# A change to a kernel

A Trainium2 kernel in Tile. Each change is traced through the code before it is run; then its result is given, and at the end why.

## The inputs

From the reference program:

~~~python
D_MODEL = 1024
BATCH = 1
SEQ = 1024
DEPTH = 1
CTX_LEN = 256
GRID_W = 64
EPS = 1e-6
SSD_EXPAND = 2
D_INNER = SSD_EXPAND * D_MODEL
HEAD_DIM = 64
N_HEADS = D_INNER // HEAD_DIM
N_GROUPS = 8
HEADS_PER_GROUP = N_HEADS // N_GROUPS
D_STATE = 128
D_CONV = 5
CHUNK = 128
DT_MIN = 1e-3
DT_MAX = 1e-1
GS = N_GROUPS * D_STATE
CONV_DIM = D_INNER + 2 * GS
FFT_WIDTH = D_MODEL
FFT_GROUPS = 8
FFT_GROUP_DIM = FFT_WIDTH // FFT_GROUPS
N_BRANCH = 2
DT_START = CONV_DIM
Z_START = DT_START + 2 * N_HEADS
FFT_START = Z_START + D_INNER
GATE_START = FFT_START + FFT_WIDTH
IN_WIDTH = GATE_START + N_BRANCH * D_MODEL
SSD_IN_WIDTH = Z_START
D_FF = 256 * ((8 * D_MODEL + 3 * 256 - 1) // (3 * 256))
kernel_name = 'hybrid_ssd_fourier_dit_block'
_first_inputs = setup_inputs
_narrow_inputs = setup_inputs
~~~

The reference program's inputs, by name, type and shape:

~~~text
x: float32 [1, 1024, 1024]
c: float32 [1, 1024]
ctx: float32 [1, 256, 1024]
c_ctx: float32 [1024]
w_ada: float32 [1, 1024, 6144]
b_ada: float32 [1, 6144]
norm1_g: float32 [1, 1024]
w_in: float32 [1, 1024, 9280]
conv_w: float32 [1, 5, 4096]
conv_b: float32 [1, 4096]
dt_bias: float32 [1, 2, 32]
a_log: float32 [1, 2, 32]
d_skip: float32 [1, 32]
ssd_norm_g: float32 [1, 2048]
w_ssd_out: float32 [1, 2048, 1024]
w_fft_out: float32 [1, 1024, 1024]
w_o: float32 [1, 1024, 1024]
norm2_g: float32 [1, 1024]
w_ffn_in: float32 [1, 1024, 5632]
w_ffn_out: float32 [1, 2816, 1024]
final_g: float32 [1024]
~~~

## The kernel

This version passes the check below. Parts that the changes do not touch are left out, as marked.

~~~python
import math
from contextlib import ExitStack
import numpy as np
import concourse.bass as bass
import concourse.tile as tile
from concourse import mybir
F32 = mybir.dt.float32
F32R = mybir.dt.float32r
AF = mybir.ActivationFunctionType
ALU = mybir.AluOpType
PSUM = bass.MemoryType.PSUM
P = 128
D = 1024
KT = D // P
L = 1024
LC = 256
NT = L // P
NTA = (L + LC) // P
NG = 8
HPG = 4
# ... lines 21 to 33 left out
def tables():
# ... lines 35 to 50 left out
    def stage_c(blk, sign):
# ... lines 52 to 56 left out
        for j, (r, c) in enumerate(outs):
# ... lines 58 to 68 left out
    tri_f = np.triu(np.ones((128, 128)))
    tri_b = np.tril(np.ones((128, 128)))
    e127 = np.zeros((128, 128))
    e127[127] = 1
    e0 = np.zeros((128, 128))
    e0[0] = 1
    c32 = lambda a: np.ascontiguousarray(a.astype(np.float32))
    return dict(
        t_four=c32(np.concatenate([stage_a, stage_b, cp0, cp1, cq0, cq1], axis=1)),
        t_misc=c32(np.concatenate([np.eye(128), tri_f, tri_b, e127, e0, np.ones((128, 128))], axis=1)),
    )
def layout(x, c, ctx, c_ctx, w_ada, b_ada, norm1_g, w_in, conv_w, conv_b, dt_bias, a_log,
# ... lines 81 to 86 left out
    out["xN"] = cc(x[0].reshape(NT, P, D))
# ... lines 88 to 92 left out
    out["rows"] = cc(np.concatenate([dt_bias[0].reshape(-1), a_log[0].reshape(-1), d_skip[0].reshape(-1)])[None, :])
# ... lines 94 to 103 left out
    out["wgate"] = kblk(wi[:, 7232:], P).reshape(16, P, 1024)
# ... lines 105 to 110 left out
    sel = [wf[:, k1], wf[:, neg[k1]], wf[:, k3], wf[:, neg[k3]]]
    sel = [s.reshape(4, P, 8, P).transpose(2, 1, 0, 3).reshape(8, P, 512) for s in sel]
    out["wfft"] = cc(np.stack([np.concatenate([sel[0], sel[2]], axis=2),
                               np.concatenate([sel[1], sel[3]], axis=2)], axis=1))
# ... lines 115 to 124 left out
def _build(nc, tc, h, o, hook, stop, es):
# ... lines 126 to 133 left out
    s_x = [scratch(f"s_x{g}", [P, 2, NTA, P]) for g in range(NG)]
    s_bt = [scratch(f"s_bt{g}", [P, NTA, P]) for g in range(NG)]
    s_bT = [scratch(f"s_bT{g}", [P, L]) for g in range(NG)]
    s_cT = [scratch(f"s_cT{g}", [P, L]) for g in range(NG)]
    s_a = scratch("s_a", [NG, NT, 2, HPG, P])
    s_gate = [scratch(f"s_gate{j}", [P, L]) for j in range(16)]
    s_y = [scratch(f"s_y{j}", [P, L]) for j in range(16)]
    s_u = [scratch(f"s_u{j}", [P, NT, 256]) for j in range(4)]
    s_xn = [scratch(f"s_xn{j}", [P, D]) for j in range(NT)]
    s_s = [scratch(f"s_s{j}", [P, L]) for j in range(NFF)]
    s_g = [scratch(f"s_g{j}", [1, D]) for j in range(2)]
    s_dt = scratch("s_dt", [64, 1280])
    s_q = scratch("s_q", [8, P, 512])
    s_ca = [scratch(f"s_ca{i}", [NFF // 2, P, 512]) for i in range(4)]
    s_cw = [scratch(f"s_cw{i}", [NFF // 2, P, 512]) for i in range(4)]
    const = es.enter_context(pool("const"))
    misc = const.tile([P, 6, P], F32, name="misc")
    nc.sync.dma_start(out=misc, in_=h["t_misc"].rearrange("p (a b) -> p a b", b=P))
    ident, tri_f, tri_b, e127, e0, ones = [misc[:, i, :] for i in range(6)]
    vecs = const.tile([P, NV], F32, name="vecs")
    nc.sync.dma_start(out=vecs, in_=h["vecs"])
    nhalf = const.tile([P, 16], F32, name="nhalf")
    nc.vector.memset(nhalf, -0.5)
    onec = const.tile([P, 1], F32, name="onec")
    nc.vector.memset(onec, 1.0 / D)
    ada = const.tile([P, 16, 2], F32, name="ada")
    sc1 = const.tile([P, 2, KT], F32, name="sc1")
    sv = const.tile([P, 2, KT], F32, name="sv")
    ada2 = const.tile([P, 16], F32, name="ada2")
    sc2 = const.tile([P, 8], F32, name="sc2")
# ... lines 164 to 170 stand in the diff
        return wsplit(raw, cols)
    def wsplit(raw, cols=1024, eng=None):
        hi = wp.tile([P, 1024], F32R, name="whi", bufs=NHL)
        lo = wp.tile([P, 1024], F32R, name="wlo", bufs=NHL)
        nc.scalar.copy(out=hi[:, :cols], in_=raw[:, :cols])
        (eng or nc.gpsimd).tensor_tensor(out=lo[:, :cols], in0=raw[:, :cols], in1=hi[:, :cols].bitcast(F32), op=ALU.subtract)
        return hi, lo
    def mm3(ps, a, b, start, stop):
        nc.tensor.matmul(ps, lhsT=a[0], rhs=b[0], start=start, stop=False)
        nc.tensor.matmul(ps, lhsT=a[0], rhs=b[1], start=False, stop=False)
        nc.tensor.matmul(ps, lhsT=a[1], rhs=b[0], start=False, stop=stop)
    def mm3m(dsts, a, start, stop):
        for i, j in ((0, 0), (0, 1), (1, 0)):
            for ps, b in dsts:
                nc.tensor.matmul(ps, lhsT=a[i], rhs=b[j], start=start and (i, j) == (0, 0),
                                 stop=stop and (i, j) == (1, 0))
    hstack, hstack_t, right = ExitStack(), ExitStack(), ExitStack()
    hpool = hstack.enter_context(pool("hpool", "left"))
    h_hi = [hpool.tile([P, L], F32R, name=f"hhi{k}") for k in range(KT)]
    h_lo = [hpool.tile([P, L], F32R, name=f"hlo{k}") for k in range(KT)]
    dpool = right.enter_context(pool("dpool", "right"))
# ... lines 192 to 199 stand in the diff
    hcpool = phA.enter_context(pool("hcpool", "right"))
    hc_hi = [hcpool.tile([P, LC], F32R, name=f"hchi{k}") for k in range(KT)]
    hc_lo = [hcpool.tile([P, LC], F32R, name=f"hclo{k}") for k in range(KT)]
    ppm = phA.enter_context(pool("ppm", "left", space=PSUM))
    def in_ps():
        return ppm.tile([P, 512], F32, name="mm", bufs=3)
    def in_k(pss, w, k, ctx):
        sl = slice(k * P, k * P + P)
        dst = [(pss[0], (h_hi[k][:, 0:512], h_lo[k][:, 0:512])), (pss[1], (h_hi[k][:, 512:], h_lo[k][:, 512:]))]
        if ctx:
            dst.append((pss[2][:, :LC], (hc_hi[k], hc_lo[k])))
        mm3m(dst, (w[0][:, sl], w[1][:, sl]), k == 0, k == KT - 1)
    with pool("p0", "right") as p0, pool("pp0", "left", space=PSUM) as pp0:
        svt = p0.tile([P, 2 * KT], F32, name="svt")
        nc.vector.tensor_scalar(out=svt, in0=vecs[:, 0:16], scalar1=0.5, scalar2=None, op0=ALU.mult)
        th = p0.tile([P, 16], F32, name="th")
        nc.scalar.activation(out=th, in_=svt, func=AF.Tanh)
        nc.vector.scalar_tensor_tensor(out=sv.rearrange("p a b -> p (a b)"), in0=th, scalar=1.0, in1=svt,
                                       op0=ALU.add, op1=ALU.mult)
        xt = [p0.tile([P, L], F32, name=f"xt{k}") for k in range(KT)]
        ct = p0.tile([P, KT, LC], F32, name="ct")
        wa = {}
        def ada_load(hf, k):
            w = wa[(hf, k)] = p0.tile([P, 2, 512], F32, name="wa", bufs=5)
            nc.sync.dma_start(out=w, in_=h["wada1"][hf, k].rearrange("p (a b) -> p a b", a=2))
        def ada_k(hf, k):
            if (hf, k) not in wa:
                ada_load(hf, k)
            w = wa.pop((hf, k))
# ... lines 229 to 237 left out
        def sumsq(src, n, name):
            acc = p0.tile([P, n], F32, name=name)
            for k in range(KT):
                sq = acc if k == 0 else p0.tile([P, L], F32, name="sq", bufs=2)[:, :n]
                nc.scalar.activation(out=sq, in_=src(k), func=AF.Square)
                if k:
                    nc.vector.tensor_tensor(out=acc, in0=acc, in1=sq, op=ALU.add)
            return acc
# ... lines 246 to 254 left out
        def rstd_bcast(rs, t0, nt):
            dg = p0.tile([P, L], F32, name="sq", bufs=2)[:, :512].rearrange("p (a b) -> p a b", b=P)
            for t in range(nt):
                nc.vector.tensor_scalar(out=dg[:, t, :], in0=ident, scalar1=rs[:, t0 + t:t0 + t + 1], scalar2=None, op0=ALU.mult)
# ... lines 259 to 261 left out
        def ada_end(hf):
            gr = p0.tile([2, 2, 512], F32, name="gr", bufs=1)
            tp = pp0.tile([P, 512], F32, name="gtr", tag="cps", bufs=1)
            for s in (1, 0):
                nc.scalar.copy(out=gr[:, s, :], in_=gv[hf][1 - s][:2, :])
            for s in (1, 0):
                for q in range(4):
                    nc.tensor.transpose(tp[:, (4 * s + q) * 2:(4 * s + q) * 2 + 2], gr[:, s, q * P:q * P + P], ident[:2, :2])
            for s in (1, 0):
                c0 = 8 * s + 4 * hf
                nc.vector.tensor_tensor(out=ada[:, c0:c0 + 4, :], in0=tp[:, 8 * s:8 * s + 8].rearrange("p (a b) -> p a b", b=2),
                                        in1=vecs[:, V_BA + c0:V_BA + c0 + 4, None].to_broadcast([P, 4, 2]), op=ALU.add)
            ks = slice(4 * hf, 4 * hf + 4)
            nc.vector.scalar_tensor_tensor(out=sc1[:, :, ks], in0=ada[:, 8 + 4 * hf:12 + 4 * hf, :].rearrange("p k b -> p b k"), scalar=1.0,
                                           in1=vecs[:, None, V_N1 + 4 * hf:V_N1 + 4 * hf + 4].to_broadcast([P, 2, 4]),
# ... lines 277 to 281 left out
        def modulated(k):
            sc, sh = sc1[:, 0, k:k + 1], ada[:, k, 0:1]
            if k < 4:
                nc.vector.tensor_scalar(out=xt[k], in0=xt[k], scalar1=sc, scalar2=sh, op0=ALU.mult, op1=ALU.add)
                nc.scalar.copy(out=h_hi[k], in_=xt[k])
# ... lines 287 to 294 left out
            nc.scalar.activation(out=cm, in_=cm, func=AF.Identity, scale=sc1[:, 1, k:k + 1], bias=ada[:, k, 1:2])
            nc.scalar.copy(out=hc_hi[k], in_=cm)
            nc.gpsimd.tensor_tensor(out=hc_lo[k], in0=cm, in1=hc_hi[k].bitcast(F32), op=ALU.subtract)
        gv = [[pp0.tile([P, 512], F32, name="gv", bufs=2) for _ in range(2)] for _ in range(2)]
        with tc.manual_schedule(engines={mybir.EngineType.PE, mybir.EngineType.SP}):
# ... lines 300 to 310 left out
            rs = rstd(sqacc, NT)
# ... lines 312 to 343 left out
    pa = phA.enter_context(pool("pa", "right"))
    ppa = phA.enter_context(pool("ppa", "left", space=PSUM))
    def ttile():
        return tpool.tile([P, 1024], F32R, name="tq", bufs=12)
    def small(p=P, cols=512):
        return pa.tile([p, cols], F32, name="sm", tag="sm", bufs=4)
    pads = [pa.tile([P, 1286], F32, name=f"pad{i}") for i in range(2)]
# ... lines 351 to 356 left out
    for nm in ("tr", "mm"):
        ppa.tile([P, 512], F32, name=nm, bufs=2 if nm == "tr" else 3)
    nmm = [0]
    def a_ps(n):
        nmm[0] += 1
        return [ppa.tile([P, 512], F32, name="mm", bufs=3) if nmm[0] % 2 else in_ps() for _ in range(n)]
    def a_transposes(b, part):
        dst = s_x[b // 2][:, b % 2] if b < 16 else s_bt[b - 16]
        q0, nq = ((0, 4), (4, 4), (8, 2))[part]
        tp = ppa.tile([P, 4, P], F32, name="tr", bufs=2)
        for q in range(nq):
            c0 = (q0 + q) * P if q0 < 8 else 1026 + q * P
            nc.tensor.transpose(tp[:, q, :], csl[b][:, c0:c0 + P], ident)
        st = small().rearrange("p (a b) -> p a b", b=P)
        nc.scalar.copy(out=st[:, :nq, :], in_=tp[:, :nq, :])
        nc.sync.dma_start(out=dst[:, q0:q0 + nq], in_=st[:, :nq, :])
    def a_conv(b, pd):
        kind = "x" if b < 16 else ("b" if b < 24 else "c")
        n = 1024 if kind == "c" else 1282
        v = csl[b] = pa.tile([P, 1282], F32, name="cv", bufs=2)
        nc.scalar.activation(out=v[:, :n], in_=pd[:, 0:n], func=AF.Identity, scale=cwh[:, 5 * b:5 * b + 1],
# ... lines 378 to 392 left out
    def single_end(b, pss):
        pd = pads[b % 2]
        nc.scalar.copy(out=pd[:, 2:514], in_=pss[0])
        nc.scalar.copy(out=pd[:, 514:1026], in_=pss[1])
        nc.scalar.copy(out=pd[:, 1028:1284], in_=pss[2][:, :LC])
# ... lines 398 to 401 left out
    hB11, hB12, hB21, hB22 = quad(0, 0), quad(0, 1), quad(1, 0), quad(1, 1)
    hT1, hT2, hT3 = [None] * 4, [None] * 4, [None] * 4
    hT4 = hB12
    def h_combos():
        for i in range(4):
            for q in range(2):
                nc.sync.dma_start(out=s_q[2 * i + q], in_=hB12[i][q].bitcast(F32))
        for i in range(4):
            f = []
            for src in (hB11, hB12, hB21, hB22):
                t = small()
# ... lines 413 to 415 left out
            def put(src, dst, e):
                nc.scalar.copy(out=dst[0], in_=src)
# ... lines 418 to 420 left out
            tt(out=b11, in0=b12, in1=b11, op=ALU.subtract)
            tt(out=b12, in0=b22, in1=b12, op=ALU.subtract)
            tt(out=b22, in0=b22, in1=b11, op=ALU.subtract)
            tt(out=b21, in0=b21, in1=b22, op=ALU.subtract)
            hT1[i], hT2[i], hT3[i] = [put(src, tuple(t[:, 512 * q:512 * q + 512] for q in range(2)), e) for src, t, e in
                                      ((b11, ttile(), 0), (b22, ttile(), 1), (b12, ttile(), 0))]
            put(b21, hT4[i], 1)
    def prod(a, b, ps, c=None, cps=None, c0=0, first=True, last=True):
        for i in range(4):
            sl = slice(i * P, i * P + P)
            lhs = (a[0][:, sl], a[1][:, sl])
            for x, y in ((0, 0), (0, 1), (1, 0)):
                if b is not None:
                    nc.tensor.matmul(ps, lhsT=lhs[x], rhs=b[i][y], start=i == 0 and (x, y) == (0, 0), stop=i == 3 and (x, y) == (1, 0))
                if cps is not None:
                    nc.tensor.matmul(cps, lhsT=lhs[x], rhs=(hc_hi, hc_lo)[y][c0 + i], start=first and i == 0 and (x, y) == (0, 0),
                                     stop=last and i == 3 and (x, y) == (1, 0))
    def pair(src, tr, ctx, emit, late=False):
        raw = []
        for q in range(2):
            r = wp.tile([P, 1024], F32, name="wraw", bufs=NRAW)
            nc.sync.dma_start(out=r, in_=src[q])
            raw.append(r)
        tt = nc.vector.tensor_tensor
        tr = list(tr)
# ... lines 446 to 452 stand in the diff
        cps = None
        if ctx:
            cps, = a_ps(1)
        cx = (lambda j: cps[:, 256 * j:256 * j + 256]) if ctx else (lambda j: None)
        prod(halves(w0, 0), hB11, p1, cps=cx(0), c0=0, last=False)
        prod(halves(w0, 512), hB21, p2, cps=cx(0), c0=4, first=False)
        trs()
        w1 = wsplit(raw[1]) if ctx else None
        if not ctx:
            hi = wp.tile([P, 1024], F32R, name="whi", bufs=NHL)
            lo = wp.tile([P, 1024], F32R, name="wlo", bufs=NHL)
            nc.scalar.copy(out=hi[:, 512:], in_=raw[1][:, 512:])
            tt(out=lo[:, 512:], in0=raw[1][:, 512:], in1=hi[:, 512:].bitcast(F32), op=ALU.subtract)
            w1 = (hi, lo)
        a11, a12, a21, a22 = raw[0][:, :512], raw[0][:, 512:], raw[1][:, :512], raw[1][:, 512:]
        tt(out=a22, in0=a21, in1=a22, op=ALU.add)
        tt(out=a21, in0=a11, in1=a21, op=ALU.subtract)
        tt(out=a11, in0=a22, in1=a11, op=ALU.subtract)
        tt(out=a12, in0=a12, in1=a11, op=ALU.subtract)
        def fourth():
            ps, = a_ps(1)
            if ctx:
                prod(halves(w1, 0), None, None, cps=cx(1), c0=0, last=False)
            prod(halves(w1, 512), hT4, ps, cps=cx(1), c0=4, first=False)
            trs()
            return ps
        def one(w, c, b):
            ps, = a_ps(1)
            prod(halves(w, c), b, ps)
            trs()
            return ps
# ... lines 484 to 497 left out
        emit(p1, p2, p3, p4, p5, p6, p7, cps)
    def combine(c11, c12, c21, c22, p1, p2, p3, p4, p5, p6, p7):
        tt = nc.vector.tensor_tensor
        u = pa.tile([P, 512], F32, name="cu", bufs=1)
        nc.scalar.copy(out=u, in_=p1)
        tt(out=c11, in0=u, in1=p2, op=ALU.add)
        tt(out=c12, in0=u, in1=p6, op=ALU.add)
        tt(out=c21, in0=c12, in1=p7, op=ALU.add)
        tt(out=c12, in0=c12, in1=p3, op=ALU.add)
        tt(out=c22, in0=c21, in1=p5, op=ALU.add)
        tt(out=c12, in0=c12, in1=p5, op=ALU.add)
        tt(out=c21, in0=c21, in1=p4, op=ALU.add)
    def block_pair(b):
        ctx = b < 24
        def emit(p1, p2, p3, p4, p5, p6, p7, cps):
            if ctx:
                for q in range(2):
                    nc.scalar.copy(out=pads[q][:, 1028:1284], in_=cps[:, 256 * q:256 * q + 256])
            combine(pads[0][:, 2:514], pads[0][:, 514:1026], pads[1][:, 2:514], pads[1][:, 514:1026], p1, p2, p3, p4, p5, p6, p7)
            for q in range(2):
                a_conv(b + q, pads[q])
        tr = [(bb, part) for bb in (b - 2, b - 1) for part in range(3)] if b <= 24 else []
        pair([h["wxbc"][b], h["wxbc"][b + 1]], tr, ctx, emit, b == 2)
    def dt_product():
        w = wload(h["wdt"], 512)
        pss = a_ps(3)
        for k in range(KT):
            sl = slice(64 * k, 64 * k + 64)
            mm3m([(pss[0][:64], (h_hi[k][:, 0:512], h_lo[k][:, 0:512])),
                  (pss[1][:64], (h_hi[k][:, 512:], h_lo[k][:, 512:])),
                  (pss[2][:64, :LC], (hc_hi[k], hc_lo[k]))], (w[0][:, sl], w[1][:, sl]), k == 0, k == KT - 1)
        dT = pa.tile([P, 1282], F32, name="cv", bufs=2)[:64]
        nc.scalar.copy(out=dT[:, 0:512], in_=pss[0][:64])
# ... lines 531 to 613 stand in the diff
        for k in range(KT):
            sl = slice(k * P, k * P + P)
            mm3m([(pss[0], (h_hi[k][:, 0:512], h_lo[k][:, 0:512])), (pss[1], (h_hi[k][:, 512:], h_lo[k][:, 512:]))],
                 (hi[:, sl], lo[:, sl]), k == 0, k == KT - 1)
        for hf in range(2):
            g_ = pa.tile([P, 512], F32, name="cu", bufs=1)
            nc.scalar.activation(out=g_, in_=pss[hf], func=AF.Tanh, scale=0.5)
            nc.sync.dma_start(out=s_gate[j][:, 512 * hf:512 * hf + 512], in_=g_)
    dt_product()
    gate_single(15)
    pss1 = single_mm(1)
    h_combos()
    single_end(0, pss0)
# ... lines 627 to 650 stand in the diff
        wstack.close()
        return
    phB = ExitStack()
    gtp = hstack.enter_context(pool("gtp", "left"))
    ppg_ = hstack.enter_context(pool("ppg", "left", space=PSUM))
    pb = phB.enter_context(pool("pb", "right"))
    ppb = phB.enter_context(pool("ppb", "right", space=PSUM))
    GSCHED = (0, 0, 0, 0, 0, 0, 0)
    NPRE = 96 + 4 * sum(GSCHED)
    RT = 1
    ZSB, FOFF = 12, 4
    def fill_ps():
        return ppg_.tile([P, 512], F32, name="fill", bufs=3)
    zs_of = {}
    def tm_units(wi):
        w = [wload(h["wzf"][wi, kh]) for kh in range(2)]
        for t in range(NT):
            ps = fill_ps()[:, :256]
            for k in range(KT):
                hi, lo = w[k // 4]
                wsl = slice((k % 4) * 256, (k % 4) * 256 + 256)
                tsl = slice(t * P, t * P + P)
                mm3(ps, (h_hi[k][:, tsl], h_lo[k][:, tsl]), (hi[:, wsl], lo[:, wsl]), k == 0, k == KT - 1)
            if wi < NG:
                z = pb.tile([P, 256], F32, name="zs", bufs=ZSB)
                nc.scalar.activation(out=z, in_=ps, func=AF.Tanh, scale=0.5)
                nc.vector.scalar_tensor_tensor(out=z, in0=z, scalar=1.0, in1=ps, op0=ALU.add, op1=ALU.mult)
                zs_of[(wi, t)] = z
            else:
                u = pb.tile([P, 256], F32, name="ust", bufs=2)
                nc.scalar.copy(out=u, in_=ps)
                nc.sync.dma_start(out=s_u[wi - NG][:, t, :], in_=u)
            yield
    def gate_units(j):
        hi, lo = wload(h["wgate"][j])
        pss = [fill_ps() for _ in range(2)]
        for k in range(KT):
# ... lines 688 to 690 left out
            if k == KT - 1:
                for hf in range(2):
                    gt = gtp.tile([P, 512], F32, name="gt", bufs=2)
                    nc.scalar.activation(out=gt, in_=pss[hf], func=AF.Tanh, scale=0.5)
# ... lines 695 to 697 left out
    bc4 = lambda ap: ap.rearrange("p (a j) -> p a j", a=2)[:, :, :, None].to_broadcast([P, 2, 2, HD])
    v4 = lambda ap: ap.rearrange("p (a j e) -> p a j e", a=2, e=HD)
    vj = lambda ap: ap.rearrange("p (j e) -> p j e", e=HD)
    bcj = lambda ap: ap[:, :, None].to_broadcast([P, HPG, HD])
    orf = [8, 9, 0, 1, 2, 3, 4, 5, 6]
    orb = [9, 8, 7, 6, 5, 4, 3, 2, 1]
    class Group:
        def __init__(self, g):
# ... lines 706 to 710 left out
            self.yz = [None] * NT
# ... lines 712 to 732 left out
        def state_a(self, i):
            g, cf, cb = self.g, orf[i], orb[i]
            xf = pb.tile([P, 256], F32, name="xwf", bufs=2)
            xb = pb.tile([P, 256], F32, name="xwb", bufs=2)
            nc.vector.tensor_tensor(out=v4(xf), in0=self.X(cf), in1=bc4(wst_all[:, cf, self.hs]), op=ALU.mult)
            nc.gpsimd.tensor_tensor(out=v4(xb), in0=self.X(cb), in1=bc4(wst_all[:, cb, 32 + 4 * g:36 + 4 * g]), op=ALU.mult)
            self.st[i] = (xf, xb)
        def state_b(self, i):
            g, cf, cb = self.g, orf[i], orb[i]
            xf, xb = self.st.pop(i)
            st = ppb.tile([P, 512], F32, name="st", bufs=1)
            nc.tensor.matmul(st[:, 0:256], lhsT=self.Bt(cf), rhs=xf, start=True, stop=True)
            nc.tensor.matmul(st[:, 256:512], lhsT=self.Bt(cb), rhs=xb, start=True, stop=True)
            for d, S in ((0, self.Sf), (1, self.Sb)):
                sn = pb.tile([P, 256], F32, name=f"S{d}", bufs=9)
                sv_ = st[:, 256 * d:256 * d + 256]
                if i == 0:
                    nc.scalar.copy(out=sn, in_=sv_)
                else:
                    for j in range(HPG):
                        hd_ = slice(j * HD, j * HD + HD)
                        nc.vector.scalar_tensor_tensor(out=sn[:, hd_], in0=S[-1][:, hd_], scalar=decp[:, i, d, 4 * g + j:4 * g + j + 1],
                                                       in1=sv_[:, hd_], op0=ALU.mult, op1=ALU.add)
                S.append(sn)
        def y_load(self, c):
# ... lines 758 to 760 left out
            nc.sync.dma_start(out=abc.rearrange("p a b c -> p (a b c)"),
                              in_=s_a[self.g, c].rearrange("d j l -> (d j l)")[None, :].broadcast_to([P, 1024]))
            self.abc = abc
        def y_a(self, c):
# ... lines 765 to 771 left out
            for d in range(2):
                for j in range(HPG):
                    hd = 32 * d + 4 * g + j
                    nc.scalar.activation(out=abc[:, d, j, :], in_=abc[:, d, j, :], func=AF.Identity, scale=-1.0, bias=a_all[:, c, hd:hd + 1])
            E = abc[:, 0]
            nc.vector.copy_predicated(out=E, mask=tri_b.bitcast(mybir.dt.int32)[:, None, :].to_broadcast([P, HPG, P]), data=abc[:, 1])
            nc.scalar.activation(out=E, in_=E, func=AF.Exp)
            G = pb.tile([P, HPG, P], F32, name="G", bufs=2)
            nc.vector.tensor_tensor(out=G, in0=E, in1=cb[:, None, :].to_broadcast([P, HPG, P]), op=ALU.mult)
# ... lines 781 to 783 left out
            nc.vector.scalar_tensor_tensor(out=cd, in0=cb, scalar=1.0, in1=ident, op0=ALU.mult, op1=ALU.mult, accum_out=dg[:, 4:5])
            nc.vector.scalar_tensor_tensor(out=dg[:, 0:4], in0=dt_all[:, c, 32 + 4 * g:36 + 4 * g], scalar=dg[:, 4:5],
                                           in1=rows[:, 128 + 4 * g:132 + 4 * g], op0=ALU.mult, op1=ALU.add)
            y2 = pb.tile([P, 2, HPG, HD], F32, name="y2", bufs=2)
            eab = ea_all[:, c, :].rearrange("p (d h) -> p d h", d=2)[:, :, self.hs]
            nc.vector.tensor_tensor(out=y2, in0=yo.rearrange("p (d j e) -> p d j e", d=2, e=HD),
                                    in1=eab[:, :, :, None].to_broadcast([P, 2, HPG, HD]), op=ALU.mult)
# ... lines 791 to 803 left out
        def y_b2(self, c):
            yd, xd = self.yq.pop(c)
# ... lines 806 to 809 left out
            nc.vector.tensor_tensor(out=yc, in0=yc, in1=zs_of.pop((self.g, c)), op=ALU.mult)
            nc.scalar.activation(out=xd, in_=yc, func=AF.Square, accum_out=self.ssq[:, c % 2:c % 2 + 1])
            self.yz[c] = yc
            if c % 2 == 1:
# ... lines 814 to 816 left out
                nc.gpsimd.tensor_tensor(out=rs, in0=ssq, in1=nhalf[:, :2], op=ALU.pow)
                for cc in (c - 1, c):
                    nc.scalar.activation(out=self.yz[cc], in_=self.yz[cc], func=AF.Copy, scale=rs[:, cc % 2:cc % 2 + 1])
        def y_c(self, c):
            if c % 2 == 0:
                self.yst = pb.tile([P, 2, 2, P], F32, name="yst", bufs=1)
            tp = ppb.tile([P, 512], F32, name="ytr", bufs=1)
            for hh in range(2):
                nc.tensor.transpose(tp[:, hh * P:hh * P + P], self.yz[c][:, hh * P:hh * P + P], ident)
            for hh in range(2):
                gi = V_SG + 2 * self.g + hh
                nc.scalar.activation(out=self.yst[:, hh, c % 2, :], in_=tp[:, hh * P:hh * P + P], func=AF.Copy,
                                     scale=vecs[:, gi:gi + 1])
            self.yz[c] = None
            if c % 2 == 1:
                for hh in range(2):
                    nc.sync.dma_start(out=s_y[2 * self.g + hh][:, (c - 1) * P:(c + 1) * P],
                                      in_=self.yst[:, hh].rearrange("p a b -> p (a b)"))
    def fill_stream():
        yield from tm_units(0)
        jg = 2 * NGP
        for g in range(NG - 1):
            for _ in range(GSCHED[g]):
                yield from gate_units(jg)
                jg += 1
# ... lines 842 to 848 stand in the diff
    nfill = [0]
    def run_fill(n):
        while nfill[0] < n:
            nfill[0] += 1
            try:
                next(fill)
            except StopIteration:
                return
    groups = {0: Group(0)}
    groups[0].load_states()
    groups[0].state_a(0)
    for i in range(9):
        if i + 1 < 9:
            groups[0].state_a(i + 1)
        groups[0].state_b(i)
        run_fill(i)
    run_fill(8)
    LAG = 4
    nticks = NG * NT
    groups[0].y_load(0)
    for n in range(nticks + LAG + 1):
        g, c = divmod(n, NT)
        if n < nticks:
            if c == 0 and g + 1 < NG:
                groups[g + 1] = Group(g + 1)
                groups[g + 1].load_states()
                groups[g + 1].state_a(0)
        if n >= 1 and n - 1 < nticks:
            groups[(n - 1) // NT].y_b((n - 1) % NT)
            groups[(n - 1) // NT].y_b2((n - 1) % NT)
        if n < nticks:
            groups[g].y_a(c)
            if n + 1 < nticks:
                groups[(n + 1) // NT].y_load((n + 1) % NT)
            if g + 1 < NG:
# ... lines 884 to 887 left out
        if n >= LAG and n - LAG < nticks:
            groups[(n - LAG) // NT].y_c((n - LAG) % NT)
        if n < nticks - NT:
            run_fill(8 + FOFF + ((NPRE - 8 - FOFF) * (n + 1)) // (nticks - NT))
# ... lines 892 to 901 left out
    pq = right.enter_context(pool("pq", "right"))
    ph = [pq.tile([P, 16, 33], F32R, name=f"ph{i}") for i in range(8)]
    pl = [pq.tile([P, 16, 33], F32R, name=f"pl{i}") for i in range(8)]
    xh64 = pq.tile([8, 16, 33], F32R, name="xh64")
    xl64 = pq.tile([8, 16, 33], F32R, name="xl64")
# ... lines 907 to 914 left out
    with pool("pc", "right") as pc, pool("ppc", "right", space=PSUM) as ppc:
# ... lines 916 to 920 left out
        def stage_c_evac(b0, b1, hi, lo, np_):
# ... lines 922 to 926 left out
            for a, b, src in hv:
                nc.scalar.copy(out=a, in_=src)
# ... lines 929 to 937 left out
        U, at, bt = {}, {}, {}
        def stage_a(i):
            pr, gg = divmod(i, 2)
            if gg == 0:
                U[pr] = pc.tile([P, NT, 256], F32, name="U", bufs=2)
                nc.sync.dma_start(out=U[pr], in_=s_u[pr])
            at[i] = pc.tile([P, 8, 16, 8], F32, name="at", bufs=3)
            for hf in range(2):
                ps = ppc.tile([P, 512], F32, name="sab", bufs=4)
                for t in range(4):
                    nc.tensor.matmul(ps[:, t * P:t * P + P], lhsT=U[pr][:, 4 * hf + t, gg * P:gg * P + P], rhs=t_a, start=True, stop=True)
                psv = ps.rearrange("p (r i c) -> p i r c", i=8, c=8)
                if hf == 0:
                    nc.scalar.copy(out=at[i][:, :, 0:8, :], in_=psv)
                else:
                    nc.vector.tensor_copy(out=at[i][:, :, 8:16, :], in_=psv)
        def stage_b(i):
# ... lines 955 to 957 left out
            for hf in range(2):
                ps = ppc.tile([P, 512], F32, name="sab", bufs=4)
                for t in range(4):
                    nc.tensor.matmul(ps[:, t * P:t * P + P], lhsT=at[i][:, 4 * hf + t].rearrange("p r c -> p (r c)"), rhs=t_b,
                                     start=True, stop=True)
                psv = ps.rearrange("p (i d k) -> p i d k", d=2, k=64)
                if hf == 0:
                    nc.scalar.copy(out=bt[pr][:, 0:4, :, gg, :], in_=psv)
                else:
                    nc.vector.tensor_copy(out=bt[pr][:, 4:8, :, gg, :], in_=psv)
# ... lines 968 to 991 left out
    def y_split(pl_, i, rbufs, bufs):
# ... lines 993 to 999 left out
        nc.scalar.copy(out=hi, in_=raw)
        nc.vector.tensor_tensor(out=lo, in0=raw, in1=hi.bitcast(F32), op=ALU.subtract)
        return hi, lo
    with pool("pc2", "left") as pc, pool("ppc2", "left", space=PSUM) as ppc:
# ... lines 1004 to 1011 left out
        for jd in range(8):
# ... lines 1013 to 1016 left out
            ra, rb = wf_.pop(jd)
# ... lines 1018 to 1035 left out
            for hf in range(2):
                nc.scalar.copy(out=sqs[:, 8 * hf:8 * hf + 8, :], in_=sq[hf][:, :264].rearrange("p (r c) -> p r c", c=33))
# ... lines 1038 to 1057 left out
    with pool("pd", "left") as pd_, pool("ppd", "left", space=PSUM) as ppd:
        ada_acc = [None]
        def ada_step(i):
# ... lines 1061 to 1063 left out
            acc = ada_acc[0]
            w = pdx.tile([P, 2, 512], F32, name="dx", tag="dx", bufs=5)
            nc.sync.dma_start(out=w, in_=h["wada2"][piece, 2 * kk:2 * kk + 2, :, 512 * q:512 * q + 512].rearrange("k p c -> p k c"))
            for r in range(2):
                k = 2 * kk + r
                if k == 0:
                    nc.vector.tensor_scalar(out=acc, in0=w[:, 0, :], scalar1=sv[:, 0, 0:1], scalar2=None, op0=ALU.mult)
                else:
                    nc.vector.scalar_tensor_tensor(out=acc, in0=w[:, r, :], scalar=sv[:, 0, k:k + 1], in1=acc, op0=ALU.mult, op1=ALU.add)
            if kk == 3:
                cps = ppd.tile([P, 512], F32, name="aps", bufs=1)
                if piece in (0, 3):
                    nc.tensor.matmul(cps[:1, :], lhsT=ones[:, 0:1], rhs=acc, start=True, stop=True)
                    row = w[:1, 0, :]
                    nc.scalar.copy(out=row, in_=cps[:1, :])
                    nc.sync.dma_start(out=s_g[piece // 3][:, 512 * q:512 * q + 512], in_=row)
                else:
                    c0 = 8 * piece - 8 + 4 * q
                    for j in range(4):
                        nc.tensor.matmul(cps[:, j:j + 1], lhsT=acc[:, j * P:j * P + P], rhs=ones[:, 0:1], start=True, stop=True)
                    nc.vector.tensor_tensor(out=ada2[:, c0:c0 + 4], in0=cps[:, 0:4],
                                            in1=vecs[:, V_BA + 24 + c0:V_BA + 28 + c0], op=ALU.add)
        for kh in range(2):
# ... lines 1087 to 1089 left out
            for jd in range(8):
# ... lines 1091 to 1101 left out
                for hf in range(2):
# ... lines 1103 to 1105 left out
                    if kh == 1:
                        a, b = mtile(F32R), mtile(F32R)
                        nc.scalar.copy(out=a, in_=m1[jd][hf])
# ... lines 1109 to 1117 left out
    def bcast_row(pl_, name, j, scale, rtag="growr"):
# ... lines 1119 to 1126 left out
        if scale != 1.0:
            nc.vector.tensor_scalar(out=t, in0=t, scalar1=scale, scalar2=None, op0=ALU.mult)
        return t
    opB11, opB21 = [None] * 4, [None] * 4
    def msplit(src, e=0):
        a, b = mtile(F32R), mtile(F32R)
        nc.scalar.copy(out=a, in_=src)
# ... lines 1134 to 1136 left out
    with pool("pe", "left") as pe, pool("ppe", "left", space=PSUM) as ppe:
        g1bc = bcast_row(pe, "g1bc", 0, 0.5, "xx1")
        ssq = pe.tile([P, NT, 2], F32, name="essq")
        xx = {}
        for dh in range(2):
# ... lines 1142 to 1149 left out
            for k in range(KT):
# ... lines 1151 to 1158 left out
                nc.scalar.copy(out=hi, in_=raw)
                nc.gpsimd.tensor_tensor(out=lo, in0=raw, in1=hi.bitcast(F32), op=ALU.subtract)
                wo.append((hi, lo))
            for t in range(NT):
                hf, tt = t // 4, t % 4
                ts_ = slice(tt * P, tt * P + P)
                ps = ppe.tile([P, 512], F32, name="em", bufs=3)
                for k in range(KT):
                    mm3(ps, (mg[k][hf][0][:, ts_], mg[k][hf][1][:, ts_]), wo[k], k == 0, k == KT - 1)
# ... lines 1168 to 1170 left out
                nc.vector.tensor_tensor(out=x_, in0=ps, in1=g1bc[:, ds_], op=ALU.mult)
                (nc.gpsimd if dh == 1 and t < NT - 1 else nc.vector).tensor_tensor(out=x_, in0=x_, in1=xr, op=ALU.add)
# ... lines 1173 to 1181 left out
                for q in range(2):
                    nc.vector.tensor_scalar(out=xx[(t, q)], in0=xx[(t, q)], scalar1=ms[:, 1:2], scalar2=None, op0=ALU.mult)
                    tp = ppe.tile([P, 4, P], F32, name="etr", bufs=2)
                    for i in range(4):
                        nc.tensor.transpose(tp[:, i, :], xx[(t, q)][:, i * P:i * P + P], ident)
                    for i in range(4):
                        k = 4 * q + i
                        if i % 2:
                            nc.scalar.activation(out=h2[hf][:, k, ts_], in_=tp[:, i, :], func=AF.Identity,
                                                 scale=sc2[:, k:k + 1], bias=sh2[:, k:k + 1])
# ... lines 1192 to 1206 left out
    def opsplit(src, e):
        a = fa.tile([P, 512], F32R, name="oph", bufs=5)
        b = fa.tile([P, 512], F32R, name="opl", bufs=5)
        nc.scalar.copy(out=a, in_=src)
        (nc.gpsimd if e else nc.vector).tensor_tensor(out=b, in0=src, in1=a.bitcast(F32), op=ALU.subtract)
        return a, b
    def product(ps, a, b):
        for i in range(4):
            sl = slice(i * P, i * P + P)
            mm3(ps, (a[0][:, sl], a[1][:, sl]), b[i], i == 0, i == 3)
# ... lines 1217 to 1234 left out
    def tsplit(src, e=0):
        a = mp2.tile([P, 512], F32R, name="m2", tag="m2", bufs=24)
        b = mp2.tile([P, 512], F32R, name="m2", tag="m2", bufs=24)
        nc.scalar.copy(out=a, in_=src)
# ... lines 1239 to 1269 left out
    with pool("fb", "right") as fb, pool("fg", "right") as fg:
        def sums(k, dst, b11, b21, b12, b22, first):
            t = [fg.tile([P, 512], F32, name="fo", bufs=5) for _ in range(4)]
            for q, (x, y, op) in enumerate(first(t)):
# ... lines 1274 to 1290 left out
        for j in range(NFF):
# ... lines 1292 to 1294 left out
            s1, w2, s3, w4 = wc.pop(j) if j in wc else w_combos(j)
            if j not in f12:
                f_first(j)
            p1, p2 = f12.pop(j)
# ... lines 1299 to 1302 left out
            fw.pop((j, 0))
            fw.pop((j, 1))
# ... lines 1305 to 1310 left out
            nc.scalar.copy(out=u, in_=p1)
            nc.vector.tensor_tensor(out=c11, in0=u, in1=p2, op=ALU.add)
            nc.scalar.copy(out=c12, in_=p3)
# ... lines 1314 to 1332 left out
    with pool("pg", "left") as pg:
# ... lines 1334 to 1342 left out
        def product_steps(operands, nl=0, split_b=None):
            nset[0] += 1
            acc = [ppf.tile([P, 512], F32, name="fp", bufs=5) if nset[0] % 2 or i == 0 else
                   ppx.tile([P, 512], F32, name="fq", bufs=3) for i in range(4)]
            def mms(t, k, a, b):
                sl = slice(t * P, t * P + P)
                mm3(acc[t], (a[0][:, sl], a[1][:, sl]), b, k == 0, k == KH - 1)
# ... lines 1350 to 1359 left out
            return acc
        def bsplit(src):
            a = pg.tile([P, 512], F32R, name="gbh", bufs=3)
            b = pg.tile([P, 512], F32R, name="gbl", bufs=3)
            nc.scalar.copy(out=a, in_=src)
            nc.vector.tensor_tensor(out=b, in0=src, in1=a.bitcast(F32), op=ALU.subtract)
            return a, b
        def acc4(nm):
            return [pg.tile([P, 512], F32, name=f"{nm}{t}") for t in range(4)]
# ... lines 1369 to 1384 left out
        for t in range(4):
            nc.scalar.copy(out=x1[t], in_=p1[t])
# ... lines 1387 to 1403 left out
        gss = pg.tile([P, NT, 4], F32, name="gss")
# ... lines 1405 to 1415 left out
        for t in range(4):
            nc.scalar.copy(out=x5[t], in_=p5[t])
# ... lines 1418 to 1441 left out
        with tc.manual_schedule(engines={mybir.EngineType.PE}):
            p4 = product_steps(ops4, 3)
            for t in range(4):
# ... lines 1445 to 1448 left out
                nc.scalar.activation(out=x5[t], in_=x5[t], func=AF.Copy, scale=rs)
# ... lines 1450 to 1452 left out
def kernel(**inputs):
# ... lines 1454 to 1458 left out
    o = nc.dram_tensor("out_y", (NT, P, D), F32, kind="ExternalOutput").ap()
# ... lines 1460 to 1464 left out
~~~

## The check

Each version is built for the chip and then run in the instruction-level simulator with its race detector on. The run must end, and the outputs must be finite and agree with the reference within bounds. A version can fail by a data race, a semaphore race, a deadlock, NaN or inf, wrong values, a read of memory that it has not written, or a refusal by the build. The simulator fills memory that was never written with NaN and refuses most reads of bytes that still belong to an earlier tile. Tile gives a tile its slot at its first write; tiles of one tag take their slots in the order in which the code first writes them, while other ready work may be reordered; a deadlock over slots is found when the kernel is built. The race detector takes semaphore waits and drains, with what follows from them, as order. Queue order serves between TensorE's matmuls and transposes, except in the row-tile case below; on another engine it does not order a compute instruction's write after an earlier compute instruction's read, whatever the distance. It also counts as data races, when nothing orders them, two engines on one PSUM bank and 32-partition quadrant, reads included; two matmuls from different row tiles of one tiling mode into one bank and quadrant; and two Pool instructions in which different Q7 cores both read or both write the same 16 partitions, the cores being counted from each operand's start partition. A wait on an engine's compute instruction covers its earlier compute instructions. Most reads of SBUF or PSUM bytes last written under another tensor's name are refused, padding included.

## Change 1, to the kernel above

~~~diff
--- before.py
+++ after.py
@@ -164,7 +164,7 @@
     wstack = ExitStack()
     wp = wstack.enter_context(pool("wp", "right"))
     NRAW, NHL = 2, 3
-    NGP, DTP = 5, 14
+    NGP = 5
     def wload(src, cols=1024):
         raw = wp.tile([P, 1024], F32, name="wraw", bufs=NRAW)
         nc.sync.dma_start(out=raw[:, :cols], in_=src)
@@ -192,8 +192,9 @@
     dt_all = dpool.tile([P, NTA, 64], F32, name="dt_all")
     a_all = dpool.tile([P, NTA, 64], F32, name="a_all")
     wst_all = dpool.tile([P, NTA, 64], F32, name="wst_all")
-    ea_all = dpool.tile([P, NT, 64], F32, name="ea_all")
-    decp = dpool.tile([P, 9, 2, 32], F32, name="decp")
+    ead = dpool.tile([P, NT * 64 + 9 * 64], F32, name="ead")
+    ea_all = ead[:, :NT * 64].rearrange("p (a b) -> p a b", b=64)
+    decp = ead[:, NT * 64:].rearrange("p (a b c) -> p a b c", b=2, c=32)
     rows = dpool.tile([P, 160], F32, name="rows")
     nc.sync.dma_start(out=rows, in_=h["rows"].broadcast_to([P, 160]))
     phA = ExitStack()
@@ -446,7 +447,8 @@
         def trs(n=1):
             for _ in range(n):
                 if tr:
-                    a_transposes(*tr.pop(0))
+                    f = tr.pop(0)
+                    f() if callable(f) else a_transposes(*f)
         w0 = wsplit(raw[0])
         p1, = a_ps(1)
         p2, = a_ps(1)
@@ -531,83 +533,104 @@
         nc.scalar.copy(out=dT[:, 512:1024], in_=pss[1][:64])
         nc.scalar.copy(out=dT[:, 1024:1280], in_=pss[2][:64, :LC])
         nc.sync.dma_start(out=s_dt, in_=dT[:, :1280])
-    def phase_dt():
-        dT = pa.tile([P, 1282], F32, name="cv", bufs=2)[:64]
-        nc.sync.dma_start(out=dT[:, :1280], in_=s_dt)
-        ue = pa.tile([P, 1282], F32, name="cv", bufs=2)
-        u = ue[:, :640].rearrange("p (a b) -> p a b", b=64)
-        for q0 in (0, 5):
+    def dt_steps():
+        u = dt_all
+        uf = u.rearrange("p a b -> p (a b)")
+        e = ead[:, :640]
+        r = pq = a_all.rearrange("p a b -> p (a b)")
+        acc = wst_all.rearrange("p a b -> p (a b)")
+        ex = acc.rearrange("p (a b) -> p a b", b=64)
+        da = e.rearrange("p (a b) -> p a b", b=64)
+        ae = rows[:, 64:128]
+        cf = [1.0 / ((2 * k + 1) * 4.0 ** k) for k in range(9)]
+        stt = nc.vector.scalar_tensor_tensor
+        keep = {}
+        def load():
+            dT = keep["dT"] = pa.tile([P, 1282], F32, name="cv", bufs=2)[:64]
+            nc.sync.dma_start(out=dT[:, :1280], in_=s_dt)
+            nc.scalar.activation(out=ae, in_=ae, func=AF.Exp)
+        def turn(q0):
+            dT = keep["dT"]
             tp = ppa.tile([P, 512], F32, name="tr", bufs=2)
             for q in range(5):
                 nc.tensor.transpose(tp[:, q * 64:q * 64 + 64], dT[:, (q0 + q) * P:(q0 + q + 1) * P], ident[:64, :64])
             nc.vector.tensor_tensor(out=u[:, q0:q0 + 5, :], in0=tp[:, :320].rearrange("p (a b) -> p a b", b=64),
                                     in1=rows[:, None, 0:64].to_broadcast([P, 5, 64]), op=ALU.add)
-        uf = u.rearrange("p a b -> p (a b)")
-        e = ue[:, 640:1280]
-        r = pq = a_all.rearrange("p a b -> p (a b)")
-        acc = wst_all.rearrange("p a b -> p (a b)")
-        nc.vector.scalar_tensor_tensor(out=e, in0=uf, scalar=-1.0, in1=uf, op0=ALU.mult, op1=ALU.min)
-        nc.scalar.activation(out=e, in_=e, func=AF.Exp)
-        nc.vector.tensor_scalar(out=r, in0=e, scalar1=2.0, scalar2=None, op0=ALU.add)
-        nc.vector.reciprocal(out=r, in_=r)
-        nc.vector.scalar_tensor_tensor(out=e, in0=e, scalar=2.0, in1=r, op0=ALU.mult, op1=ALU.mult)
-        nc.vector.tensor_tensor(out=pq, in0=e, in1=e, op=ALU.mult)
-        cf = [1.0 / ((2 * k + 1) * 4.0 ** k) for k in range(9)]
-        nc.vector.tensor_scalar(out=acc, in0=pq, scalar1=cf[8], scalar2=None, op0=ALU.mult)
-        for k in range(7, 0, -1):
-            nc.vector.scalar_tensor_tensor(out=acc, in0=acc, scalar=cf[k], in1=pq, op0=ALU.add, op1=ALU.mult)
-        nc.vector.scalar_tensor_tensor(out=acc, in0=acc, scalar=1.0, in1=e, op0=ALU.add, op1=ALU.mult)
-        dtf = dt_all.rearrange("p a b -> p (a b)")
-        nc.vector.scalar_tensor_tensor(out=dtf, in0=uf, scalar=0.0, in1=acc, op0=ALU.max, op1=ALU.add)
-        ae = rows[:, 64:128]
-        nc.scalar.activation(out=ae, in_=ae, func=AF.Exp)
-        da = e.rearrange("p (a b) -> p a b", b=64)
-        nc.vector.scalar_tensor_tensor(out=da, in0=dt_all, scalar=-1.0, in1=ae[:, None, :].to_broadcast([P, NTA, 64]),
-                                       op0=ALU.mult, op1=ALU.mult)
-        for d, tri in ((0, tri_f), (1, tri_b)):
+        def soft_a():
+            stt(out=e, in0=uf, scalar=-1.0, in1=uf, op0=ALU.mult, op1=ALU.min)
+            nc.scalar.activation(out=e, in_=e, func=AF.Exp)
+            nc.vector.tensor_scalar(out=r, in0=e, scalar1=2.0, scalar2=None, op0=ALU.add)
+            nc.vector.reciprocal(out=r, in_=r)
+        def soft_b():
+            stt(out=e, in0=e, scalar=2.0, in1=r, op0=ALU.mult, op1=ALU.mult)
+            nc.vector.tensor_tensor(out=pq, in0=e, in1=e, op=ALU.mult)
+            nc.vector.tensor_scalar(out=acc, in0=pq, scalar1=cf[8], scalar2=None, op0=ALU.mult)
+        def poly(k0):
+            for k in (k0, k0 - 1):
+                if k > 0:
+                    stt(out=acc, in0=acc, scalar=cf[k], in1=pq, op0=ALU.add, op1=ALU.mult)
+        def soft_c():
+            stt(out=acc, in0=acc, scalar=1.0, in1=e, op0=ALU.add, op1=ALU.mult)
+            stt(out=uf, in0=uf, scalar=0.0, in1=acc, op0=ALU.max, op1=ALU.add)
+            stt(out=da, in0=dt_all, scalar=-1.0, in1=ae[:, None, :].to_broadcast([P, NTA, 64]), op0=ALU.mult, op1=ALU.mult)
+        def cumulate():
+            for d, tri in ((0, tri_f), (1, tri_b)):
+                ps = ppa.tile([P, 512], F32, name="tr", bufs=2)
+                nc.tensor.matmul(ps[:, :320], lhsT=tri, rhs=da[:, :, 32 * d:32 * d + 32], start=True, stop=True)
+                nc.scalar.copy(out=a_all[:, :, 32 * d:32 * d + 32], in_=ps[:, :320].rearrange("p (a b) -> p a b", b=32))
+        def ends(d):
             ps = ppa.tile([P, 512], F32, name="tr", bufs=2)
-            nc.tensor.matmul(ps[:, :320], lhsT=tri, rhs=da[:, :, 32 * d:32 * d + 32], start=True, stop=True)
-            nc.scalar.copy(out=a_all[:, :, 32 * d:32 * d + 32], in_=ps[:, :320].rearrange("p (a b) -> p a b", b=32))
-        ex = acc.rearrange("p (a b) -> p a b", b=64)
-        for d, sel in ((0, e127), (1, e0)):
-            ps = ppa.tile([P, 512], F32, name="tr", bufs=2)
-            nc.tensor.matmul(ps[:, :320], lhsT=sel, rhs=a_all[:, :, 32 * d:32 * d + 32], start=True, stop=True)
+            nc.tensor.matmul(ps[:, :320], lhsT=(e127, e0)[d], rhs=a_all[:, :, 32 * d:32 * d + 32], start=True, stop=True)
             psv = ps[:, :320].rearrange("p (a b) -> p a b", b=32)
             nc.vector.tensor_tensor(out=ex[:, :, 32 * d:32 * d + 32], in0=psv, in1=a_all[:, :, 32 * d:32 * d + 32], op=ALU.subtract)
-            order = [8, 9, 0, 1, 2, 3, 4, 5, 6] if d == 0 else [9, 8, 7, 6, 5, 4, 3, 2, 1]
-            for i, c_ in enumerate(order):
-                nc.scalar.activation(out=decp[:, i, d, :], in_=psv[:, c_, :], func=AF.Exp)
-        nc.scalar.activation(out=ex, in_=ex, func=AF.Exp)
-        nc.vector.tensor_tensor(out=wst_all, in0=dt_all, in1=ex, op=ALU.mult)
-        nc.scalar.activation(out=ea_all, in_=a_all[:, :NT, :], func=AF.Exp)
-        ar = pa.tile([P, 1282], F32, name="cv", bufs=2)[:64, :1024].rearrange("p (a b) -> p a b", b=P)
-        for q0 in (0, 4):
+            if d == 0:
+                nc.scalar.activation(out=decp[:, 0:2, 0, :], in_=psv[:, 8:10, :], func=AF.Exp)
+                nc.scalar.activation(out=decp[:, 2:9, 0, :], in_=psv[:, 0:7, :], func=AF.Exp)
+            else:
+                nc.scalar.activation(out=decp[:, :, 1, :], in_=psv[:, 9:0:-1, :], func=AF.Exp)
+        def weights():
+            nc.scalar.activation(out=ex, in_=ex, func=AF.Exp)
+            nc.vector.tensor_tensor(out=wst_all, in0=dt_all, in1=ex, op=ALU.mult)
+            nc.scalar.activation(out=ea_all, in_=a_all[:, :NT, :], func=AF.Exp)
+        def rows_out(q0):
+            if q0 == 0:
+                keep["ar"] = pa.tile([P, 1282], F32, name="cv", bufs=2)[:64, :1024].rearrange("p (a b) -> p a b", b=P)
+            ar = keep["ar"]
             tp = ppa.tile([P, 4, P], F32, name="tr", bufs=2)
             for q in range(4):
                 nc.tensor.transpose(tp[:64, q, :], a_all[:, q0 + q, :], ident)
             nc.scalar.activation(out=ar[:, q0:q0 + 4, :], in_=tp[:64], func=AF.Copy, scale=-1.0)
-        for d in range(2):
-            for g in range(NG):
-                nc.sync.dma_start(out=s_a[g, :, d].rearrange("c j l -> j c l"),
-                                  in_=ar[32 * d + 4 * g:32 * d + 4 * g + 4])
-        lg, cl = u[:, :NT, :], dt_all[:, :NT, :]
-        el = e[:, :NT * 64].rearrange("p (a b) -> p a b", b=64)
-        dc = pa.tile([P, 1282], F32, name="cv", bufs=2)[:, :NT * 64].rearrange("p (a b) -> p a b", b=64)
-        nc.vector.tensor_scalar(out=dc, in0=cl, scalar1=1.2e-38, scalar2=None, op0=ALU.max)
-        nc.scalar.activation(out=lg, in_=dc, func=AF.Ln)
-        nc.scalar.activation(out=el, in_=lg, func=AF.Exp, scale=-1.0)
-        nc.vector.tensor_tensor(out=el, in0=el, in1=dc, op=ALU.mult)
-        nc.vector.scalar_tensor_tensor(out=lg, in0=el, scalar=-1.0, in1=lg, op0=ALU.add, op1=ALU.add)
-        nc.vector.tensor_tensor(out=a_all[:, :NT, :], in0=lg, in1=a_all[:, :NT, :], op=ALU.subtract)
-        nc.vector.tensor_tensor(out=tri_b, in0=tri_b, in1=ident, op=ALU.subtract)
-    def gate_pair(j):
+            if q0 == 4:
+                for d in range(2):
+                    for g in range(NG):
+                        nc.sync.dma_start(out=s_a[g, :, d].rearrange("c j l -> j c l"),
+                                          in_=ar[32 * d + 4 * g:32 * d + 4 * g + 4])
+        def log_a():
+            le = pa.tile([P, 1282], F32, name="cv", bufs=2)
+            keep["lg"], keep["el"] = [le[:, 512 * q:512 * q + 512].rearrange("p (a b) -> p a b", b=64) for q in range(2)]
+            dc = keep["dc"] = pa.tile([P, 1282], F32, name="cv", bufs=2)[:, :NT * 64].rearrange("p (a b) -> p a b", b=64)
+            nc.vector.tensor_scalar(out=dc, in0=dt_all[:, :NT, :], scalar1=1.2e-38, scalar2=None, op0=ALU.max)
+            nc.scalar.activation(out=keep["lg"], in_=dc, func=AF.Ln)
+            nc.scalar.activation(out=keep["el"], in_=keep["lg"], func=AF.Exp, scale=-1.0)
+        def log_b():
+            lg, el = keep["lg"], keep["el"]
+            nc.vector.tensor_tensor(out=el, in0=el, in1=keep["dc"], op=ALU.mult)
+            stt(out=lg, in0=el, scalar=-1.0, in1=lg, op0=ALU.add, op1=ALU.add)
+            nc.vector.tensor_tensor(out=a_all[:, :NT, :], in0=lg, in1=a_all[:, :NT, :], op=ALU.subtract)
+            nc.vector.tensor_tensor(out=tri_b, in0=tri_b, in1=ident, op=ALU.subtract)
+        part = lambda f, *a: (lambda: f(*a))
+        both = lambda f, x, y: (lambda: (f(x), f(y)))
+        return [[load, both(turn, 0, 5), soft_a, soft_b, part(poly, 7), part(poly, 5)],
+                [lambda: (poly(3), poly(1)), soft_c, cumulate, both(ends, 0, 1), weights, both(rows_out, 0, 4)],
+                [log_a, log_b]]
+    def gate_pair(j, tr=()):
         def emit(p1, p2, p3, p4, p5, p6, p7, cps):
             combine(pads[0][:, 2:514], pads[0][:, 514:1026], pads[1][:, 2:514], pads[1][:, 514:1026], p1, p2, p3, p4, p5, p6, p7)
             for q in range(2):
                 g_ = pads[q][:, 2:1026]
                 nc.scalar.activation(out=g_, in_=g_, func=AF.Tanh, scale=0.5)
                 nc.sync.dma_start(out=s_gate[j + q], in_=g_)
-        pair([h["wgate"][j], h["wgate"][j + 1]], [], False, emit)
+        pair([h["wgate"][j], h["wgate"][j + 1]], tr, False, emit)
     def gate_single(j):
         hi, lo = wload(h["wgate"][j])
         pss = a_ps(2)
@@ -627,24 +650,26 @@
     single_end(1, pss1)
     steps = [("x", b) for b in range(2, 24, 2)]
     for i in range(4):
-        steps += [("g", 2 * i), ("x", 24 + 2 * i)]
+        steps += [("x", 24 + 2 * i), ("g", 2 * i)]
     steps += [("g", 8)]
+    def restore(i):
+        for q in range(2):
+            t = small()
+            nc.sync.dma_start(out=t, in_=s_q[2 * i + q])
+            nc.vector.tensor_copy(out=hB12[i][q], in_=t)
+    rest = [lambda i=i: restore(i) for i in range(4)]
+    nothing = lambda: None
+    later = dt_steps() + [[], [nothing, nothing] + rest]
     for i, (kd, b) in enumerate(steps):
         if kd == "x":
             block_pair(b)
         else:
-            gate_pair(b)
-        if i == DTP:
-            phase_dt()
-    for i in range(4):
-        for q in range(2):
-            t = small()
-            nc.sync.dma_start(out=t, in_=s_q[2 * i + q])
-            nc.vector.tensor_copy(out=hB12[i][q], in_=t)
+            gate_pair(b, later.pop(0))
+    gate_single(14)
     hstack_t.close()
     phA.close()
     if hook is not None:
-        for nm, t in (("dt_all", dt_all), ("a_all", a_all), ("wst_all", wst_all), ("ea_all", ea_all), ("decp", decp)):
+        for nm, t in (("dt_all", dt_all), ("a_all", a_all), ("wst_all", wst_all), ("ead", ead)):
             hook(nm, t)
     if stop == "A":
         right.close(); hstack.close()
@@ -842,7 +867,7 @@
             if g in (1, 3, 5, 6):
                 yield from tm_units(NG + (1, 3, 5, 6).index(g))
             yield from tm_units(g + 1)
-        while jg < 15:
+        while jg < 14:
             yield from gate_units(jg)
             jg += 1
     fill = fill_stream()
~~~

### Trace

1. Hunks in order.
 - `NGP = 5`: drops the name `DTP`.
 - `ead`: one [P, 1088] F32 tile replaces `ea_all` (512) and `decp` (576). Both names become views at columns 0..511 and 512..1087.
 - `trs`: an entry of `tr` may now be a callable.
 - `phase_dt` becomes `dt_steps`, three lists of closures. It touches `dt_all`, `a_all`, `wst_all`, `ead`, `rows`, `tri_b`, tags "cv" and "tr", and scratch `s_dt` and `s_a`.
 - `gate_pair` takes `tr`.
 - Step order: each ("x", 24+2i) now comes before ("g", 2i).
 - Restoring `hB12` moves into the last gate pair, and `gate_single(14)` is added.
 - The hook names change, and the fill loop ends at `jg < 14`.

2. `DTP` was used by `if i == DTP`, which is removed. The printed code has no other use. Space: 1088 = 512 + 576, so dpool does not grow, and "cv" keeps two slots of 1282.

3. Do the lists match the gate pairs? The gate steps are 0, 2, 4, 6, 8, five pops. `later` is three lists from `dt_steps()` plus `[]` plus `[nothing, nothing] + rest`, five entries. They land as g0: 6 closures, g2: 6, g4: 2, g6: 0, g8: 6. `pop(0)` never meets an empty list.

4. Are all six closures of a pair run? `trs()` stands once after p2, once in `fourth` and once in each `one`. Lines 484 to 497, which call `fourth` and `one`, are left out. Block 24 gives evidence: `ctx = b < 24` is False there, `late` is False, and its `tr` has six entries, (22, 0..2) and (23, 0..2). The passing code needs all six done, through the same branch as a gate pair. So six slots exist. `tr = list(tr)` copies the list, and a tuple is not callable, so the old entries still take `a_transposes(*f)`.

5. The tag "cv", two slots, run by hand. x24 transposes 22 and 23 and then its emit makes `csl[24]` and `csl[25]`; no later step transposes those, because `tr` is `[]` for b > 24. In g0 `load` makes `dT`, and both `turn` calls read it within g0. No conv runs inside a gate pair, whose emit uses `pads` and "cu". x26 then takes two more. In g2 `rows_out(0)` makes `ar`, which `rows_out(4)` stores. x28 takes two. In g4 `log_a` makes `le` and `dc`: `dc` is written first, then `lg` inside `le`. The two live tiles fill the two slots, and `log_b` ends both before x30. Every holder finishes without needing a third slot, so no cycle forms.

6. The arithmetic after aliasing `u` to `dt_all`. `turn(0)` fills chunks 0..4 and `turn(5)` fills 5..9, all ten. `soft_a` makes e = exp(-|u|) and r = 1/(e+2) in `a_all`. `soft_b` makes e = 2e·r, pq = e² over r, acc = cf[8]·pq. `poly(7)` does 7, 6; `poly(5)` 5, 4; `poly(3)` 3, 2; `poly(1)` does 1 and skips 0 by `if k > 0`. That is the old 7..1. `soft_c` writes `uf = max(uf, 0) + acc` onto itself at identical addresses, then `da` from the new `dt_all`. `ae` got its exp once, in `load`. The values agree.

7. Is `e` clobbered early? `e` is `ead[:, :640]`, so it covers all of `ea_all` and `decp[:, 0:2]`. The last reader of those columns is the matmul `rhs=da[:, :, 32 * d:32 * d + 32]` in `cumulate`. `ends` writes `decp` afterwards in code, and `weights` writes `ea_all` later still. All are accesses to one tile, so the write after read is tracked with semaphores. Nothing reads `e` afterwards, since `log_a` now has its own `el` in `le`.

8. `a_all` holds pq until `poly(1)`. `cumulate` overwrites it only after `soft_c`, and `ends`, `weights` and `rows_out` read the cumulated values. `log_b` changes it last, in g4. `wst_all` is acc, then `ex`, then the product, each an in-place elementwise step. `tri_b` loses its diagonal in `log_b`, two gate pairs after `cumulate` used it, as the old order had it.

9. The merged exps in `ends`. For d = 0 the old order was 8, 9, 0..6; `decp[:, 0:2, 0, :]` takes `psv[:, 8:10, :]` and `decp[:, 2:9, 0, :]` takes `psv[:, 0:7, :]`, which is equal. For d = 1, `psv[:, 9:0:-1, :]` names 9, 8, ..., 1, nine rows against nine of `decp[:, :, 1, :]`. All 18 row blocks are written before phase B reads them.

10. Is a negative step legal on a ScalarE read of PSUM? The Trainium skill's SBUF page says each later dimension of an operand is an element step along the partition, and reports a VectorE SBUF read stepping backwards by a row. A backward ScalarE PSUM read is not stated. Here the step is -32 elements, starting at column 288 and lowest at 32, inside the tile's 320 written columns of one bank. Whether the slicing builds it is not shown by a printed line. This remains the one open doubt.

11. VectorE's subtract and ScalarE's exps read one PSUM bank. The Trainium skill's PSUM page counts read against read as a collision there. Tile serializes two engines on one bank within a tensor, so these run in turn. The "tr" tag has two slots: `ends` uses one tile per d, and both are released after their readers.

12. Restoring `hB12` while g8 is still multiplying. `hT4 = hB12`, and `fourth` reads `hT4`. Were a restore traced before `fourth`, p4 would read restored h and be wrong. The two `nothing` entries take slot 1 (after p2) and slot 2. The hidden lines decide whether `fourth` owns slot 2; the `late` flag, true only for b = 2, where `hT4` has just been built, fits an early `fourth` elsewhere. `w1` split just before `fourth` points the same way. No printed line contradicts it. The other right operands seen, `hB11` and `hB21`, are not `hB12`, and `hT1`..`hT3` lie in `ttile`.

13. `gate_single(14)` reads `h_hi[k][:, 512:]`, which include `hB12`. All four restores, hi and lo, come earlier in code, so the matmuls wait on the copies. `restore` uses "sm" with four slots, two at a time. The DRAM bytes of `s_q` were written by `h_combos`.

14. Gate coverage: pairs give 0..9, the fill gives 10..13 (`2 * NGP` = 10), singles give 14 and 15. All sixteen `s_gate` rows are written once. The tm units number 64 + 32 = 96, equal to `NPRE`, so the schedule before the gates does not move. Draining of the fill stands in lines left out.

15. Weighing. No fault is established. The aliasing of `e` over `decp` closes on `cumulate` preceding `ends`. The riskiest new access is the restore into `hB12` inside g8, held off by `later = dt_steps() + [[], [nothing, nothing] + rest]`; a wrong slot would give wrong values. Next is the reversed slice, which could be refused by the build. The forecast is that the version passes.

Verdict before the run: it passes the check (chance of passing: 85 in 100).

### Result

The version passed the check. It also gave the right result on a Trainium2 chip.

## Why change 1 passed

A near version deadlocked:

~~~text
DeadlockException: Deadlock detected!
Tile cv_3576 (needed by I-3577, InstDMACopy from kernel.py::550) is waiting for a slot of tag 'cv' (without tag= or offset=, a tile's tag is its name) of pool 'pa' (bufs=2); all of that tag's slots are held by cv_3526, cv_3534.
Tile mm_4069 (needed by I-4071, InstMatmult from kernel.py::435) is waiting for a slot of tag 'mm' (without tag= or offset=, a tile's tag is its name) of pool 'ppa' (bufs=3); all of that tag's slots are held by mm_3891, mm_3945, mm_3990.
[cut]
~~~

From that version to this one:

~~~diff
--- before.py
+++ after.py
@@ -621,6 +621,6 @@
         part = lambda f, *a: (lambda: f(*a))
         both = lambda f, x, y: (lambda: (f(x), f(y)))
-        return [[load, both(turn, 0, 5), soft_a, soft_b, part(poly, 7), part(poly, 5), part(poly, 3)],
-                [part(poly, 1), soft_c, cumulate, both(ends, 0, 1), weights, both(rows_out, 0, 4)],
+        return [[load, both(turn, 0, 5), soft_a, soft_b, part(poly, 7), part(poly, 5)],
+                [lambda: (poly(3), poly(1)), soft_c, cumulate, both(ends, 0, 1), weights, both(rows_out, 0, 4)],
                 [log_a, log_b]]
     def gate_pair(j, tr=()):
@@ -651,5 +651,5 @@
     steps = [("x", b) for b in range(2, 24, 2)]
     for i in range(4):
-        steps += [("g", 2 * i), ("x", 24 + 2 * i)]
+        steps += [("x", 24 + 2 * i), ("g", 2 * i)]
     steps += [("g", 8)]
     def restore(i):
~~~

The weakest place is the two-slot tag "cv" at `load`, the first closure of the first gate pair. `block_pair(22)` ends with `a_conv` making `csl[22]` and `csl[23]`. Their transposes are queued in the `tr` list of `block_pair(24)`. `steps += [("x", 24 + 2 * i), ("g", 2 * i)]` puts that block before gate pair 0, so both tiles are read and freed before `load` writes its `dT`. The tiles of block 24 have no queued transposes (`if b <= 24`).

The near version had `[("g", 2 * i), ("x", 24 + 2 * i)]`. There `load` came while both tiles were still to be transposed. This matches cv_3576, needed by an InstDMACopy, with cv_3526 and cv_3534 holding both slots: by the diff's line numbers, line 550 is the DMA into `dT` in `load`, and the last two "cv" tiles before it in code order are `csl[22]` and `csl[23]`. The transposes of 22 and 23 could not overtake: their "tr" tiles come in code after those of `turn`, which need `dT`, and tiles of one tag are first written in code order. That closes the cycle. The wait of mm_4069 is likely a consequence. The deciding rule is Tile's slot order as the check states it; the message names the tag and its holders.

The trace in hindsight. The forecast was right. Step 5 decided it: "x24 transposes 22 and 23", then `load` takes a slot; it did not say that the opposite order closes a cycle. Step 8 is false in "two gate pairs after `cumulate` used it": `cumulate` runs in gate pair 2 and `log_b` in gate pair 4, the very next, so one. Its conclusion stands. Step 8 is also loose in calling each write of `wst_all` in place: `ends` writes `ex` from `psv` and `a_all`, over an `acc` that was last read in `soft_c`; this does no harm.

Steps 4, 12 and 13 rested on left-out lines: the six slots, the place of `fourth`, and which columns `quad` gives `hB12`. The part of step 14 on gate rows written by the fill did too. The result settles the doubt of step 10: the reversed slice `psv[:, 9:0:-1, :]` builds and gives right values in simulator and on the chip. It also bears out step 12's restore slots.

To carry over. When work that allocates from a shared tag is moved between pipeline steps, list which tiles still await readers in a later step, and check that those readers do not themselves need slots of another tag queued behind the moved work.
